# A change to a kernel

A Trainium2 kernel in Tile. Each change is traced through the code before it is run; then its result is given, and at the end why.

## The inputs

From the reference program:

~~~python
D_MODEL = 1024
BATCH = 1
SEQ = 1024
DEPTH = 1
ML_HEADS = 4
ML_DIM = 64
ML_WIDTH = ML_HEADS * ML_DIM
ML_CHUNK = 64
CONV_W = 4
DA_HEADS = 4
DA_QK_DIM = 32
DA_V_DIM = 2 * DA_QK_DIM
DA_WIDTH = DA_HEADS * DA_V_DIM
NSA_HEADS = 8
NSA_GROUPS = 2
NSA_REP = NSA_HEADS // NSA_GROUPS
NSA_DIM = 64
NSA_WIDTH = NSA_HEADS * NSA_DIM
NSA_KV = NSA_GROUPS * NSA_DIM
CMP_BLOCK = 32
CMP_STRIDE = 16
CMP_HIDDEN = 4 * NSA_DIM
SEL_BLOCK = 64
SEL_TOPK = 16
WINDOW = 512
Q_BLOCK = 128
D_MIX = ML_WIDTH + DA_WIDTH + NSA_WIDTH
D_FF = 4 * D_MODEL
EPS = 1e-6
FORCE_SCORE = 1e4
IN_SIZES = (ML_WIDTH, ML_WIDTH, ML_WIDTH, ML_WIDTH, ML_HEADS, ML_HEADS,
            2 * DA_HEADS * DA_QK_DIM, 2 * DA_HEADS * DA_QK_DIM, DA_WIDTH,
            NSA_WIDTH, NSA_KV, NSA_KV, NSA_KV, NSA_KV, NSA_KV, NSA_KV, 3 * NSA_HEADS)
IN_COLS = sum(IN_SIZES)
kernel_name = 'hybrid_mlstm_diffattn_nsa_block'
F32 = jnp.float32
_drawn_inputs = setup_inputs
def setup_inputs(seed: int = 0) -> dict:
    key = jax.random.key(seed)
    ks = jax.random.split(key, 18)
    def nrm(k, shape, scale):
        return jax.random.normal(k, shape, F32) * scale
    x = nrm(ks[0], (BATCH, SEQ, D_MODEL), 1.0)
    norm1 = 1.0 + nrm(ks[1], (DEPTH, D_MODEL), 0.02)
    w_in = nrm(ks[2], (DEPTH, D_MODEL, IN_COLS), D_MODEL ** -0.5)
    ml_conv = nrm(ks[3], (DEPTH, CONV_W, 2 * ML_WIDTH), CONV_W ** -0.5)
    ig_bias = nrm(ks[4], (DEPTH, ML_HEADS), 0.1)
    fg_bias = jnp.linspace(3.0, 6.0, ML_HEADS, dtype=F32)[None, :] + nrm(ks[5], (DEPTH, ML_HEADS), 0.01)
    ml_gate_bias = jnp.concatenate([ig_bias, fg_bias], axis=-1)
    ml_norm = 1.0 + nrm(ks[6], (DEPTH, ML_WIDTH), 0.02)
    da_lambda = nrm(ks[7], (DEPTH, 4, DA_QK_DIM), 0.1)
    da_norm = 1.0 + nrm(ks[8], (DEPTH, DA_WIDTH), 0.02)
    nsa_pe = nrm(ks[9], (DEPTH, 2, CMP_BLOCK, NSA_DIM), 0.1)
    nsa_w1 = nrm(ks[10], (DEPTH, 2, CMP_BLOCK * NSA_DIM, CMP_HIDDEN), (CMP_BLOCK * NSA_DIM) ** -0.5)
    nsa_w2 = nrm(ks[11], (DEPTH, 2, CMP_HIDDEN, NSA_DIM), CMP_HIDDEN ** -0.5)
    w_out = nrm(ks[12], (DEPTH, D_MIX, D_MODEL), D_MIX ** -0.5)
    norm2 = 1.0 + nrm(ks[13], (DEPTH, D_MODEL), 0.02)
    w_ff1 = nrm(ks[14], (DEPTH, D_MODEL, D_FF), D_MODEL ** -0.5)
    w_ff2 = nrm(ks[15], (DEPTH, D_FF, D_MODEL), D_FF ** -0.5)
    final_norm = 1.0 + nrm(ks[16], (D_MODEL,), 0.02)
    return {'x': x, 'norm1': norm1, 'w_in': w_in, 'ml_conv': ml_conv, 'ml_gate_bias': ml_gate_bias,
            'ml_norm': ml_norm, 'da_lambda': da_lambda, 'da_norm': da_norm, 'nsa_pe': nsa_pe,
            'nsa_w1': nsa_w1, 'nsa_w2': nsa_w2, 'w_out': w_out, 'norm2': norm2,
            'w_ff1': w_ff1, 'w_ff2': w_ff2, 'final_norm': final_norm}
def setup_inputs(seed=0):
    import zlib
    import numpy as np
    out = dict(_drawn_inputs(seed))
    spreads = {}
    factors = {'ml_norm': 83.631,
     'da_norm': 110.864,
     'nsa_pe': 38.638,
     'norm2': 12.252,
     'final_norm': 23.56,
     'nsa_w1': 3.465,
     'nsa_w2': 2.956}
    for name, (base, spread) in spreads.items():
        noise = np.random.default_rng([zlib.crc32(name.encode()), seed]).standard_normal(out[name].shape)
        drawn = base * np.exp(spread * noise) if base else spread * noise
        out[name] = jnp.asarray(drawn.astype(out[name].dtype))
    for name, factor in factors.items():
        out[name] = (out[name] * factor).astype(out[name].dtype)
    return out
~~~

## The kernel

This version passes the check below. Parts that the changes do not touch are left out, as marked.

~~~python
import math
from contextlib import ExitStack
import concourse.bass as bass
import concourse.tile as tile
from concourse import mybir
from concourse._compat import with_exitstack
F32 = mybir.dt.float32
F32R = mybir.dt.float32r
BF16 = mybir.dt.bfloat16
AF = mybir.ActivationFunctionType
ALU = mybir.AluOpType
AX = mybir.AxisListType
PSUM = bass.MemoryType.PSUM
P = 128
S = 1024
D = 1024
NT = S // P
KT = D // P
# ... lines 19 to 21 left out
LAM_INIT = 0.8 - 0.6 * math.exp(-0.3 * 0)
C_MLQ, C_MLK, C_MLV, C_MLO, C_MLI = 0, 256, 512, 768, 1024
C_DAQ, C_DAK, C_DAV = 1032, 1288, 1544
C_NSQ, C_KC, C_VC, C_KS, C_VS, C_KW, C_VW, C_NSG = 1800, 2312, 2440, 2568, 2696, 2824, 2952, 3080
# ... lines 26 to 49 left out
):
# ... lines 51 to 53 left out
    w_in_r = w_in[0].rearrange("(kt p) c -> p kt c", p=P)
    w_out_r = w_out[0].rearrange("(kt p) c -> p kt c", p=P)
    w1_r = w_ff1[0].rearrange("(kt p) c -> p kt c", p=P)
    w2_r = w_ff2[0].rearrange("(kt p) c -> p kt c", p=P)
    def rows_bc(src, n, off=0):
# ... lines 59 to 68 stand in the diff
    def unit(name, shape=(P, 1024), dt=F32):
        v = up.tile([P, UW], dt, tag="u", name=name)[:, 0:math.prod(shape[1:])]
        return v.rearrange("p (a b) -> p a b", a=shape[1]) if len(shape) == 3 else v
    groups = {}
    turns = {}
    def bank(name, shape=(P, 512), tag="d"):
# ... lines 75 to 77 left out
        return mm.tile(list(shape), F32, tag=f"p{i}", name=name, bufs=1)
# ... lines 79 to 82 left out
    def merge(*streams):
        done = [0.0] * len(streams)
        pos = [0] * len(streams)
        total = [sum(c for c, _ in st) / w for st, w in streams]
        while True:
            live = [i for i, (st, _) in enumerate(streams) if pos[i] < len(st)]
            if not live:
                return
            i = min(live, key=lambda z: done[z] / max(total[z], 1e-9))
            c, fn = streams[i][0][pos[i]]
            pos[i] += 1
            done[i] += c
            fn()
    def merged(*streams):
        res = []
        def rec(c, fn):
            return c, (lambda: res.append((c, fn)))
        merge(*[([rec(c, fn) for c, fn in st], w) for st, w in streams])
        return res
    def small(name, n, dt=F32, p=P, bufs=None):
        return sm.tile([p, n], dt, tag=name, name=name, bufs=bufs)
    def hi_lo(src, hi, lo, scale=1.0):
        nc.scalar.activation(hi, src, AF.Copy, scale=scale)
# ... lines 106 to 109 left out
    ident = const.tile([P, P], F32, name="ident")
# ... lines 111 to 117 left out
    def rstd_of(name, ss, n, width):
        v = small(name + "_v", n)
        nc.vector.tensor_scalar(v, ss, 1.0 / width, EPS, op0=ALU.mult, op1=ALU.add)
        r = small(name + "_r", n)
        nc.gpsimd.tensor_tensor(r, v, mhalf[:, :n], op=ALU.pow)
        return r
    def norm_pre(name, xt, g_bc, t):
        junk = unit(f"{name}_j{t}")
        ss = small("n_ss", 1)
# ... lines 127 to 130 left out
    def norm_post(name, xs, dst_hi, dst_lo, t):
        h, tt = t // 4, t % 4
        for z in range(2):
            pt = bank(f"{name}_pt{t}_{z}", (P, 4, P))
            for k in range(4):
                kt = 4 * z + k
                nc.tensor.transpose(pt[:, k, :], xs[:, kt * P:(kt + 1) * P], ident)
            for u in range(2):
                hi = dst_hi[h][2 * z + u][:, :, tt * P:(tt + 1) * P]
                lo = dst_lo[h][2 * z + u][:, :, tt * P:(tt + 1) * P]
# ... lines 141 to 152 left out
    nc.sync.dma_start(g1, rows_bc(norm1, D))
    def T_mov(tiles, kt, h):
        return tiles[h][kt // 2][:, kt % 2, :]
    def T_stat(tiles, kt, t):
        tt = t % 4
        return tiles[t // 4][kt // 2][:, kt % 2, tt * P:(tt + 1) * P]
    NA = 264
    o_sb = [unit(f"o{i}", (P, 4, 256)) for i in range(2)]
# ... lines 161 to 173 stand in the diff
        def load():
            st["raw"] = [unit(f"{name}_raw{q}", (P, 4, NA)) for q in range(2)]
            for q in range(2):
                o = 0
                for c0, c in cols:
                    nc.sync.dma_start(st["raw"][q][:, :, o:o + c], w_in_r[:, 4 * q:4 * q + 4, c0:c0 + c])
                    o += c
        def split():
            st["w"] = [], []
            for q in range(2):
                wh = unit(f"{name}_hi{q}", (P, 4, NA), F32R)
                wl = unit(f"{name}_lo{q}", (P, 4, NA), F32R)
                hi_lo(st["raw"][q][:, :, 0:n], wh[:, :, 0:n], wl[:, :, 0:n])
                if g0 is not None:
                    hi_lo(wg[:, 4 * q:4 * q + 4, g0:g0 + 8], wh[:, :, n:n + 8], wl[:, :, n:n + 8])
                st["w"][0].append(wh)
                st["w"][1].append(wl)
        def tok(t):
            wh, wl = st["w"]
            pt = bank(f"{name}_p{t}")
            i = 0
            for kt in range(KT):
                for a, b in ((hTh, wh), (hTl, wh), (hTh, wl)):
                    nc.tensor.matmul(pt[:, :NA], T_stat(a, kt, t), b[kt // 4][:, kt % 4, :], start=(i == 0), stop=(i == 23))
                    i += 1
            evac(t, pt)
        return [(0.1, load), (0.1, split)] + [(2.7, lambda t=t: tok(t)) for t in range(NT)]
# ... lines 201 to 206 left out
    def evC(t, pt):
# ... lines 208 to 211 left out
    def evD(t, pt):
# ... lines 213 to 224 left out
    pB = proj_tok("pB", [(C_MLV, 256)], 0, evB)
# ... lines 226 to 229 left out
    for t in range(NT):
# ... lines 231 to 234 left out
        if t + 2 < NT:
            xs.append(norm_pre("n1", xts[t + 2], g1, t + 2))
        if t == 5:
            pB[0][1]()
        if t == 7:
            pB[1][1]()
        pA[2 + t]()
# ... lines 242 to 252 stand in the diff
            wh, wl = st["w"]
            pt = bank(f"{name}_p{h}")
            i = 0
            for kt in range(KT):
                for a, b in ((wh, hTh), (wl, hTh), (wh, hTl)):
                    nc.tensor.matmul(pt, a[:, kt, :], T_mov(b, kt, h), start=(i == 0), stop=(i == 23))
                    i += 1
            evac(h, pt)
        return [(0.1, load), (0.1, split), (5.2, lambda: half(0)), (5.2, lambda: half(1))]
    def run(tasks):
        for _, fn in tasks:
            fn()
    def ahead(groups, done=0):
        res = []
        for i, g in enumerate(groups):
            if i == 0:
                res += g[done:2]
                if len(groups) > 1:
                    res.append(groups[1][0])
            body = list(g[2:])
            nxt = []
            if i + 1 < len(groups):
                nxt.append((max(1, len(body) // 2) - 1, groups[i + 1][1]))
            if i + 2 < len(groups):
                nxt.append((max(1, len(body) // 2) - 1, groups[i + 2][0]))
            for z, tsk in enumerate(body):
                res += [f for at, f in nxt if at == z]
                res.append(tsk)
        return res
    cw = const.tile([P, 4, 4], F32, name="cw")
    with nc.allow_non_contiguous_dma("conv weights"):
        for j in range(4):
# ... lines 285 to 292 stand in the diff
            cv = unit(f"mlqk{j}")
            nc.vector.tensor_scalar(cv, zp, cw[:, j, 3:4], None, op0=ALU.mult)
            for d in range(1, 4):
                nc.vector.scalar_tensor_tensor(cv[:, d:S], zp[:, 0:S - d], cw[:, j, 3 - d:4 - d], cv[:, d:S],
                                               op0=ALU.mult, op1=ALU.add)
# ... lines 298 to 315 stand in the diff
                            pattern=[[1, P]], channel_multiplier=-1)
    NR = NT * 4
    identr = mlp.tile([NR, NR], F32R, name="identr", bufs=1)
    nc.vector.tensor_copy(identr, ident[0:NR, 0:NR])
    par = mlp.tile([NR, 2, 64], F32, name="par", bufs=1)
    nc.vector.tensor_reduce(par[:, :, 0:1], ident[0:NR, 0:NR].rearrange("p (n a) -> p a n", a=2), axis=AX.X, op=ALU.add)
    nc.vector.tensor_copy(par[:, :, 1:64], par[:, :, 0:1].to_broadcast([NR, 2, 63]))
    msk = mlp.tile([NR, 2 * NT], F32, name="msk", bufs=1)
    nc.vector.tensor_reduce(msk, ident[0:NR, 0:NR].rearrange("p (n a) -> p n a", a=2), axis=AX.X, op=ALU.add)
    def mrow(name, n=P, p=NR, dt=F32):
        return mlp.tile([p, n], dt, name=name, bufs=1)
# ... lines 327 to 369 left out
        p1 = bank("mlp1", tag="pre")
# ... lines 371 to 377 left out
    def pre_weights():
        p2 = bank("mlp2", tag="pre")
# ... lines 380 to 385 left out
        nc.vector.tensor_tensor(bT, bT, cmf, op=ALU.add)
        nc.scalar.activation(bT, bT, AF.Exp, scale=-1.0)
    def pre_cols():
        pcol = bank("mlcol", tag="pre")
        for i, rows in enumerate((er, uT, bT)):
            nc.tensor.transpose(pcol[:, i * NR:(i + 1) * NR], rows, ident[0:NR, 0:NR])
        nc.vector.tensor_copy(cols.rearrange("p a c h -> p (a c h)"), pcol[:, 0:3 * NR])
        nc.vector.tensor_scalar(cols[:, 1], cols[:, 1], 0.125, None, op0=ALU.mult)
# ... lines 394 to 401 stand in the diff
    def ml_a(c):
        ck = slice(c * P, (c + 1) * P)
        pa = [bank(f"mla{c}_{a}", (P, 4, P), "ma") for a in range(2)]
        for h in range(4):
            nc.tensor.matmul(pa[h % 2][:, 2 + h // 2, :], identr[:, 4 * c + h:4 * c + h + 1].to_broadcast([NR, P]), cm,
# ... lines 407 to 428 left out
    def ml_b(c):
# ... lines 430 to 463 left out
        den = small("mlden", 4)
        nc.vector.scalar_tensor_tensor(den, num[:, :, 64], -1.0, num[:, :, 64], op0=ALU.mult, op1=ALU.max)
        nc.vector.tensor_tensor(den, den, cols[:, 2, c, :], op=ALU.max)
        nc.vector.reciprocal(den, den)
        y = mlp.tile([P, 256], F32, tag="y", name=f"mly{c}", bufs=2)
        nc.vector.tensor_tensor(y.rearrange("p (h d) -> p h d", h=4), num[:, :, 0:64],
# ... lines 470 to 477 stand in the diff
            ml_tasks.append((2.0, lambda c=c: ml_a(c + 1)))
        ml_tasks.append((2.2, lambda c=c: ml_b(c)))
    def proj_staged(nm, c0, dst, scale):
        d = {}
        def ev(h, pt):
            if h == 0:
                d["h"], d["l"] = unit(nm + "_sh", dt=F32R), unit(nm + "_sl", dt=F32R)
            hs = slice(512 * h, 512 * h + 512)
            hi_lo(pt, d["h"][:, hs], d["l"][:, hs], scale)
            if h == 1:
                nc.sync.dma_start(dst(0), f32(d["h"]))
                nc.sync.dma_start(dst(1), f32(d["l"]))
        return proj_T(nm, c0, ev)
    KH, KL = {}, {}
    def proj_keys(br, c0):
        bi = "sw".index(br)
        def ev(h, pt):
            if h == 0:
# ... lines 496 to 502 stand in the diff
                o = slice(64 - 64 * g, 128 - 64 * g)
                nc.scalar.copy(KH[br, g][r, hs], pt[r, :])
                nc.scalar.copy(KH[br, g][o, hs], pt[r, :])
                nc.vector.tensor_tensor(KL[br, g][0:64, hs], pt[r, :], f32(KH[br, g][r, hs]), op=ALU.subtract)
        return proj_T("k" + br, c0, ev)
    raws = {}
    def proj_cmp(nm, c0):
        def ev(h, pt):
            if h == 0:
                raws[nm] = [unit(f"{nm}T{g}") for g in range(2)]
            for g in range(2):
                dst = raws[nm][g]
                r = slice(64 * g, 64 * g + 64)
                eng = nc.scalar.copy if g == 0 else nc.vector.tensor_copy
                eng(dst[0:64, 512 * h:512 * h + 512], pt[r, :])
                if h == 0:
                    eng(dst[64:128, 0:511], pt[r, 1:512])
                else:
# ... lines 521 to 527 stand in the diff
    vcs = const.tile([P, 2, 2, 64], F32, name="vcs")
    def cmp_setup():
        nc.sync.dma_start(w2c, nsa_w2[0].rearrange("v (k p) d -> p v k d", p=P))
        pe_raw = unit("pe_raw")[0:32, 0:P]
        nc.sync.dma_start(pe_raw, nsa_pe[0].rearrange("v (a b) d -> (v a) (b d)", b=2))
        pe_ps = bank("pe_ps", tag="pre")
        nc.tensor.transpose(pe_ps[:, 0:32], pe_raw, ident[0:32, 0:32])
        nc.vector.tensor_copy(pe2.rearrange("p a b -> p (a b)"), pe_ps[:, 0:32])
        nc.gpsimd.memset(vcs, 0.0)
    def compress(v, nm):
        st = {}
        w1v = nsa_w1[0, v].rearrange("(a p) f -> p a f", p=P)
        def part(a4):
            if a4 == 0:
                st["pb"] = bank(f"cmp{nm}", tag="pre")
                st["w"] = []
                for i in range(2):
                    st["w"].append(unit(f"w1{nm}{i}", (P, 4, 256)))
                    nc.sync.dma_start(st["w"][i], w1v[:, 4 * i:4 * i + 4, :])
            elif a4 < 3:
                st["w"].append(unit(f"w1{nm}{a4 + 1}", (P, 4, 256)))
                nc.sync.dma_start(st["w"][a4 + 1], w1v[:, 4 * a4 + 4:4 * a4 + 8, :])
# ... lines 550 to 556 stand in the diff
                    nc.vector.tensor_scalar(blk[:, g * NCB:(g + 1) * NCB], src[:, o:o + NCB, (2 * a) % 16],
                                            pe2[:, v, a:a + 1], None, op0=ALU.add)
                nc.tensor.matmul(pb[0:2 * NCB, 0:256], blk, w1t[:, aa, :], start=(a == 0), stop=(a == 15))
        def fin():
            pb = st["pb"]
            gl_ = unit(f"gelu{nm}")
            hid, hb, g_t = (gl_[0:2 * NCB, 256 * i:256 * i + 256] for i in range(3))
            nc.scalar.copy(hb, pb[0:2 * NCB, 0:256])
# ... lines 565 to 576 left out
            po = bank(f"cmpo{nm}", tag="pre")
# ... lines 578 to 589 left out
            else:
                for g in range(2):
                    for m in range(2):
                        nc.tensor.matmul(po[0:NCB, g * 64:(g + 1) * 64],
                                         hid[:, m * 2 * NCB + g * NCB:m * 2 * NCB + (g + 1) * NCB],
                                         w2c[:, 1, m, :], start=(m == 0), stop=(m == 1))
                for r in range(2):
                    nc.vector.tensor_scalar(vcs[64 * r:64 * r + NCB, r].rearrange("p g d -> p (g d)"),
# ... lines 598 to 617 stand in the diff
    mlstk.close()
    mdiag = const.tile([P, P], BF16, name="mdiag")
    nc.gpsimd.memset(mdiag, 0.0)
    nc.gpsimd.affine_select(out=mdiag, in_=mdiag, compare_op=ALU.is_ge, fill=NEG, base=0,
                            pattern=[[-1, P]], channel_multiplier=1)
    mtail = const.tile([P, P], BF16, name="mtail")
    nc.gpsimd.memset(mtail, 0.0)
    nc.gpsimd.affine_select(out=mtail, in_=mtail, compare_op=ALU.is_gt, fill=NEG, base=0,
                            pattern=[[1, P]], channel_multiplier=-1)
    mcmp = const.tile([P, NT, 64], BF16, name="mcmp")
    nc.gpsimd.memset(mcmp, 0.0)
    nc.gpsimd.affine_select(out=mcmp, in_=mcmp, compare_op=ALU.is_ge, fill=NEG, base=-31,
# ... lines 630 to 645 stand in the diff
        lam_s = small("lam_s", 2, bufs=1)
        nc.vector.tensor_reduce(lam_s, lp, axis=AX.X, op=ALU.add)
        nc.scalar.activation(lam_s, lam_s, AF.Exp)
        nc.vector.tensor_tensor(nlam, lam_s[:, 1:2], lam_s[:, 0:1], op=ALU.subtract)
        nc.vector.tensor_scalar(nlam, nlam, -LAM_INIT, None, op0=ALU.add)
    dk = {}
    def da_keys(j):
        for jj in range(4):
            K = unit(f"dK{j}{jj}", dt=F32R)
            for b in range(2):
                src = da_d[1, j, b, 32 * jj:32 * jj + 32, :]
                nc.sync.dma_start(f32(K[64 * b:64 * b + 64]), bass.AP(tensor=src.tensor, offset=src.offset,
# ... lines 658 to 664 stand in the diff
                                                                 ap=[[S, 32], [32 * S, 4], [1, P]]))
        st["Q"] = Q
    def da_score(j, qt, hh, st):
        kl = P * (qt + 1)
        if hh == 0:
            st["rden"] = small("da_rden", 2, bufs=4)
            st["att"] = []
        dens = small("da_den", 4, bufs=4)
        ps_ = []
        for m in range(2):
            mp_ = 4 * j + 2 * hh + m
            Q, K = st["Q"][:, 2 * hh + m, :], dk[mp_]
            nm = small("da_nm", 2, bufs=8)
            s_ = []
            for z, n0 in enumerate(range(0, kl, 512)):
                n1 = min(n0 + 512, kl)
                b = bank(f"das{mp_}_{qt}_{z}", tag="ds")
                nc.tensor.matmul(b[:, 0:n1 - n0], Q, K[:, n0:n1], start=True, stop=(n1 < kl))
                if n1 == kl:
                    nc.tensor.matmul(b[:, n1 - n0 - P:n1 - n0], identb, mdiag, start=False, stop=True)
                nc.vector.tensor_reduce(nm[:, z:z + 1], b[:, 0:n1 - n0], axis=AX.X, op=ALU.max, negate=True)
# ... lines 686 to 692 stand in the diff
            ps_.append(p_)
        if kl > 512:
            nc.vector.tensor_tensor(dens[:, 0:2], dens[:, 0:2], dens[:, 2:4], op=ALU.add)
        rden = st["rden"]
        nc.vector.reciprocal(rden[:, hh:hh + 1], dens[:, 0:1])
        cf = small("da_cf", 1, bufs=4)
        nc.vector.reciprocal(cf, dens[:, 1:2])
        nc.vector.scalar_tensor_tensor(cf, cf, dens[:, 0:1], nlam, op0=ALU.mult, op1=ALU.mult)
        nc.vector.scalar_tensor_tensor(ps_[0][:, :kl], ps_[1][:, :kl], cf[:, 0:1], ps_[0][:, :kl],
                                       op0=ALU.mult, op1=ALU.add)
        st["att"].append(ps_[0])
    def da_pv(j, qt, k0, st):
        n = min(4, qt + 1 - k0)
        if k0 == 0:
            st["po"] = bank(f"dao{j}_{qt}", tag="po")
        aT = []
        for hh in range(2):
# ... lines 710 to 716 stand in the diff
            kt = k0 + k
            for hh in range(2):
                h = 2 * j + hh
                nc.tensor.matmul(st["po"][64 * hh:64 * hh + 64, 0:P], dav[kt // 4][:, kt % 4, h * 64:(h + 1) * 64],
# ... lines 721 to 738 stand in the diff
        prev = None
        for qt in range(NT):
            st = sts[qt]
            sc_t = [(0.12 * (qt + 1) + 0.2, lambda qt=qt, hh=hh, st=st: da_score(j, qt, hh, st)) for hh in range(2)]
            if qt + 1 < NT:
                sc_t.insert(0, (0.1, lambda qt=qt: da_query(j, qt + 1, sts[qt + 1])))
            tasks += sc_t if prev is None else merged((sc_t, 1.0), (prev, 1.0))
            prev = [(0.44 * min(4, qt + 1 - k0), lambda qt=qt, k0=k0, st=st: da_pv(j, qt, k0, st))
                    for k0 in range(0, qt + 1, 4)] + [(0.1, lambda qt=qt, st=st: da_fin(j, qt, st))]
        return tasks + prev
    set_banks(d=(0, 1), ds=(2, 3, 4, 5), dt=(6,), po=(7,))
# ... lines 750 to 759 stand in the diff
            src = nq_d[z, 0, :, qt * P:(qt + 1) * P]
            nc.sync.dma_start(f32(dst), bass.AP(tensor=src.tensor, offset=src.offset,
                                                ap=[[S, 64], [64 * S, 8], [1, P]]))
        st["QS"], st["M2"] = QS, M2
        st["nm"] = small("ns_nm", 16, bufs=3)
        st["nm2"] = small("ns_nm2", 16, bufs=3)
        st["cf"] = small("ns_cf", 24, bufs=4)
    def ns_cmp(qt):
        st = ns_st[qt]
# ... lines 769 to 773 left out
            nc.tensor.matmul(o, st["QS"][:, h, :], kcs_h[:, g, :], start=True, stop=False)
            nc.tensor.matmul(o, st["QS"][:, h, :], kcs_l[:, g, :], start=False, stop=False)
            nc.tensor.matmul(o, identb, mcmp[:, qt, :], start=False, stop=True)
# ... lines 777 to 783 stand in the diff
                                 accum_out=dn[:, h:h + 1])
        nc.vector.tensor_scalar(dn, dn, 1e-30, None, op0=ALU.max)
        nc.vector.reciprocal(dn, dn)
        nc.vector.tensor_tensor(dn, dn, gt[:, :, 0], op=ALU.mult)
        nc.vector.tensor_tensor(pc, pc, dn[:, :, None].to_broadcast([P, 8, 64]), op=ALU.mult)
# ... lines 789 to 795 stand in the diff
            nc.tensor.matmul(py[:, h * 64:(h + 1) * 64], pcT[:, h // 2, :], vcs[:, h % 2, h // 4, :],
                             start=True, stop=True)
        nc.scalar.copy(st["y"], py)
    def ns_range(br, qt):
        k0 = 0 if br == "s" else max(0, qt - 4)
        return k0, qt + 1 - k0
    def ns_max(qt):
        st = ns_st[qt]
        tasks = []
        for bi, br in enumerate(("s", "w")):
            k0, nk = ns_range(br, qt)
            kl = nk * P
            for pi, off in enumerate(range(0, kl, 512)):
                w = min(512, kl - off)
                nb = 512 // w
                def piece(h0, bi=bi, br=br, pi=pi, off=off, w=w, nb=nb, k0=k0, kl=kl):
# ... lines 812 to 823 left out
                    dst = (st["nm"] if pi == 0 else st["nm2"])[:, 8 * bi + h0:8 * bi + h0 + n]
                    nc.vector.tensor_reduce(dst, mx_[:, 0:n * w].rearrange("p (h k) -> p h k", h=n), axis=AX.X,
                                            op=ALU.max, negate=True)
                    if pi == 1 and h0 + n >= 8:
                        a = st["nm"][:, 8 * bi:8 * bi + 8]
                        nc.vector.tensor_tensor(a, a, st["nm2"][:, 8 * bi:8 * bi + 8], op=ALU.min)
                for h0 in range(0, 8, nb):
                    tasks.append((0.42 * w * min(nb, 8) / 1000.0 + 0.05, lambda h0=h0, f=piece: f(h0)))
# ... lines 832 to 838 stand in the diff
        tasks.append((0.15, rows))
        return [(0.05, lambda: ns_q(qt))] + tasks + [(3.5, lambda: ns_cmp(qt))]
    def ns_attn(qt):
        st = ns_st[qt]
        units = [(bi, br, k) for bi, br in enumerate(("s", "w")) for k in range(ns_range(br, qt)[1])]
        tasks = []
# ... lines 845 to 851 stand in the diff
                nc.tensor.matmul(s_, KL[br, g][0:66, ks], st["M2"][0:66, gs, :], start=True, stop=False)
                nc.tensor.matmul(s_, KH[br, g][:, ks], st["QS"][:, gs, :], start=False, stop=True)
                nc.scalar.activation(pT[:, g, :], s_, AF.Exp)
            pv = pT.rearrange("p g (r q) -> p (g r) q", r=4)
            if k == nk - 1:
                nc.gpsimd.affine_select(out=pv, in_=pv, compare_op=ALU.is_ge, fill=0.0, base=0,
# ... lines 858 to 862 left out
        def pv_(bi, br, k):
            k0, nk = ns_range(br, qt)
            kt = k0 + k
            pT = st["p", br, k]
            if k == 0:
                st["o", br] = bank(f"nso{br}{qt}", tag="ot")
            for g in (1, 0):
                c0 = P * bi + 64 * g
# ... lines 871 to 888 stand in the diff
            tasks.append((0.9, lambda u=u: score(*u)))
            if i > 0:
                tasks.append((0.9, lambda u=units[i - 1]: pv_(*u)))
        tasks.append((0.9, lambda u=units[-1]: pv_(*u)))
        return tasks
    def ns_fin(qt):
        st = ns_st[qt]
# ... lines 896 to 903 stand in the diff
            nc.tensor.transpose(pt[:, r, :], dsb[:, r, :], ident)
        cf = st["cf"][:, 0:16].rearrange("p (b g r) -> p b g r", b=2, g=2)
        nc.vector.reciprocal(cf, pt.rearrange("p r (b g z) -> p b g r z", b=2, g=2)[:, :, :, :, 0])
        for bi in range(2):
            nc.vector.tensor_tensor(cf[:, bi], cf[:, bi], gt[:, :, :, 1 + bi], op=ALU.mult)
        y = st["y"]
        for bi, br in enumerate(("s", "w")):
# ... lines 911 to 942 stand in the diff
            po = bank(f"wo{part}_{t}_{n}", tag="d")
            i = 0
            for k in range(4):
                for a, b in ((0, 0), (4, 0), (0, 1)):
                    nc.tensor.matmul(po, m_[:, a + k, :], wo[4 * part + k][b][:, ns_], start=(i == 0), stop=(i == 11))
                    i += 1
            nc.vector.tensor_tensor(x2[t][:, ns_], x2[t][:, ns_], po, op=ALU.add)
    def wo_tasks(part, ts):
# ... lines 951 to 954 left out
    set_banks(st=(0, 1), ot=(2,), ch=(3,), mx=(4,), ds=(5, 6), dt=(5, 6), po=(7,))
# ... lines 956 to 963 left out
    for qt in range(NT):
# ... lines 965 to 972 left out
    set_banks(st=(0, 1), ot=(2,), ch=(3,), mx=(4, 5), d=(6, 7))
    later = [sum((fills[q] for q in range(DQ + 1)), [])] + [fills[q] for q in range(DQ + 1, NT)]
    for qt in range(DQ, NT):
# ... lines 976 to 982 left out
    nc.sync.dma_start(g2, rows_bc(norm2, D))
    for t in range(NT):
        xs = norm_pre("n2", x2[t], g2, t)
        if t % 4 == 0:
            for q in range(4):
# ... lines 988 to 1015 stand in the diff
    def ff1(c, w):
        res = []
        for m in range(2):
            ah = unit(f"ah{c}_{m}", dt=F32R)
            al = unit(f"al{c}_{m}", dt=F32R)
            for h in range(2):
                pt = bank(f"ff1_{c}_{m}_{h}")
                i = 0
                for kt in range(KT):
                    wh, wl = (w[kt // 4][z][:, kt % 4, m * P:(m + 1) * P] for z in range(2))
# ... lines 1026 to 1029 left out
                r_ = ffp.tile([P, 512], F32, tag="fr", name=f"fr{c}{m}{h}", bufs=3)
# ... lines 1031 to 1062 left out
    for t in range(NT):
        junk = unit(f"fj{t}")
        ss = small("n_ss", 1)
# ... lines 1066 to 1072 left out
def kernel(**inputs):
# ... lines 1074 to 1080 left out
    for name in _INS:
        a = _np.ascontiguousarray(inputs[name])
        arrays[f"in_{name}_dram"] = a
        args.append(nc.dram_tensor(f"in_{name}_dram", a.shape, _mybir.dt.from_np(a.dtype), kind="ExternalInput").ap())
    for i, (shape, dtype) in enumerate(_OUTS):
        dt = _mybir.dt.from_np(_np.dtype(dtype))
        args.append(nc.dram_tensor(f"out_{i}_dram", shape, dt, kind="ExternalOutput").ap())
# ... lines 1088 to 1091 left out
~~~

## The check

Each version is built for the chip and then run in the instruction-level simulator with its race detector on. The run must end, and the outputs must be finite and agree with the reference within bounds. A version can fail by a data race, a semaphore race, a deadlock, NaN or inf, wrong values, a read of memory that it has not written, or a refusal by the build. The simulator fills memory that was never written with NaN and refuses most reads of bytes that still belong to an earlier tile. Tile gives a tile its slot at its first write; tiles of one tag take their slots in the order in which the code first writes them, while other ready work may be reordered; a deadlock over slots is found when the kernel is built. The race detector takes semaphore waits and drains, with what follows from them, as order. Queue order serves between TensorE's matmuls and transposes, except in the row-tile case below; on another engine it does not order a compute instruction's write after an earlier compute instruction's read, whatever the distance. It also counts as data races, when nothing orders them, two engines on one PSUM bank and 32-partition quadrant, reads included; two matmuls from different row tiles of one tiling mode into one bank and quadrant; and two Pool instructions in which different Q7 cores both read or both write the same 16 partitions, the cores being counted from each operand's start partition. A wait on an engine's compute instruction covers its earlier compute instructions. Most reads of SBUF or PSUM bytes last written under another tensor's name are refused, padding included.

## Change 1, to the kernel above

~~~diff
--- before.py
+++ after.py
@@ -59,10 +59,10 @@
         return bass.AP(tensor=src.tensor, offset=src.offset + off, ap=[[0, P], [1, n]])
     const = ctx.enter_context(tc.tile_pool(name="const", bufs=1))
     sm = ctx.enter_context(tc.tile_pool(name="sm", bufs=3))
-    up = ctx.enter_context(tc.tile_pool(name="up", bufs=37))
+    up = ctx.enter_context(tc.tile_pool(name="up", bufs=32))
     mm = ctx.enter_context(tc.tile_pool(name="mm", bufs=6, space=PSUM))
     dr = ctx.enter_context(tc.tile_pool(name="dr", bufs=1, space=bass.MemoryType.DRAM))
-    ymd_d = dr.tile([S, 512], F32, name="ymd_d")
+    mix_d = dr.tile([2, S, 512], F32, name="mix_d")
     da_d = dr.tile([2, 2, 2, P, S], F32, name="da_d")
     nq_d = dr.tile([2, 4, P, S], F32, name="nq_d")
     UW = 1056
@@ -161,13 +161,15 @@
     dav, vsw = [], []
     gif = const.tile([P, NT, 8], F32, name="gif")
     gns = const.tile([P, NT, 24], F32, name="gns")
+    wstk = ExitStack()
+    wT = wstk.enter_context(tc.tile_pool(name="wT", bufs=2))
     mlstk = ExitStack()
     mlp = mlstk.enter_context(tc.tile_pool(name="mlp", bufs=2, side="right"))
     vaug = mlp.tile([P, NT, 4, 65], F32, name="vaug", bufs=1)
     nc.gpsimd.memset(vaug[:, :, :, 64:65], 1.0)
     gb = const.tile([P, 8], F32, name="gb")
     nc.sync.dma_start(gb, rows_bc(ml_gate_bias, 8))
-    wg = const.tile([P, KT, 24], F32, name="wg")
+    wg = mlp.tile([P, KT, 24], F32, name="wg", bufs=1)
     def proj_tok(name, cols, g0, evac):
         st = {}
         n = sum(c for _, c in cols)
@@ -242,11 +244,11 @@
     def proj_T(name, c0, evac):
         st = {}
         def load():
-            st["raw"] = unit(f"{name}_raw", (P, KT, P))
+            st["raw"] = wT.tile([P, KT, P], F32, tag="raw", name=f"{name}_raw", bufs=2)
             nc.sync.dma_start(st["raw"], w_in_r[:, :, c0:c0 + P])
         def split():
-            wh = unit(f"{name}_hi", (P, KT, P), F32R)
-            wl = unit(f"{name}_lo", (P, KT, P), F32R)
+            wh = wT.tile([P, KT, P], F32R, tag="hi", name=f"{name}_hi", bufs=2)
+            wl = wT.tile([P, KT, P], F32R, tag="lo", name=f"{name}_lo", bufs=2)
             hi_lo(st["raw"], wh, wl)
             st["w"] = wh, wl
         def half(h):
@@ -285,8 +287,11 @@
             nc.sync.dma_start(cw[:, j, :], ml_conv[0].rearrange("w (j p) -> p j w", p=P)[:, j, :])
     mlqk = []
     def ml_conv_silu(j):
-        zp = unit(f"zp{j}")
+        z_ = []
         def ev(h, pt):
+            if h == 0:
+                z_.append(unit(f"zp{j}"))
+            zp = z_[0]
             nc.scalar.copy(zp[:, 512 * h:512 * h + 512], pt)
             if h == 0:
                 return
@@ -298,18 +303,16 @@
             nc.scalar.activation(cv, cv, AF.Silu)
             mlqk.append(cv)
         return proj_T(f"pml{j}", C_MLQ + P * j, ev)
-    gmix = const.tile([P, 512], F32, name="gmix")
-    nc.sync.dma_start(gmix[:, 0:256], rows_bc(ml_norm, 256))
-    nc.sync.dma_start(gmix[:, 256:512], rows_bc(da_norm, 256))
-    nc.vector.tensor_scalar(gmix[:, 256:512], gmix[:, 256:512], 1.0 - LAM_INIT, None, op0=ALU.mult)
-    def head_norm(name, sq, y, dst, goff):
+    gml = mlp.tile([P, 256], F32, name="gml", bufs=1)
+    nc.sync.dma_start(gml, rows_bc(ml_norm, 256))
+    def head_norm(name, sq, y, dst, gain, n):
         nc.vector.tensor_tensor(sq, y, y, op=ALU.mult)
-        ss = small(name + "_hs", 4)
-        nc.vector.tensor_reduce(ss, sq.rearrange("p (h d) -> p h d", h=4), axis=AX.X, op=ALU.add)
-        r = rstd_of("h", ss, 4, 64)
-        y3 = y.rearrange("p (h d) -> p h d", h=4)
-        nc.vector.tensor_tensor(y3, y3, r[:, :, None].to_broadcast([P, 4, 64]), op=ALU.mult)
-        nc.gpsimd.tensor_tensor(dst, y, gmix[:, goff:goff + 256], op=ALU.mult)
+        ss = small(name + "_hs", n)
+        nc.vector.tensor_reduce(ss, sq.rearrange("p (h d) -> p h d", h=n), axis=AX.X, op=ALU.add)
+        r = rstd_of(name, ss, n, 64)
+        y3 = y.rearrange("p (h d) -> p h d", h=n)
+        nc.vector.tensor_tensor(y3, y3, r[:, :, None].to_broadcast([P, n, 64]), op=ALU.mult)
+        nc.gpsimd.tensor_tensor(dst, y, gain, op=ALU.mult)
     tri = mlp.tile([P, P], F32, name="tri", bufs=1)
     nc.gpsimd.memset(tri, 1.0)
     nc.gpsimd.affine_select(out=tri, in_=tri, compare_op=ALU.is_ge, fill=0.0, base=0,
@@ -394,8 +397,10 @@
         nc.vector.tensor_scalar(msk, msk, er[:, P - 1:P], None, op0=ALU.mult)
         nc.tensor.matmul(pcol[:, 128:128 + 2 * NT], par.rearrange("p a m -> p (a m)"), msk, start=True, stop=True)
         nc.vector.tensor_copy(slast.rearrange("p c j -> p (c j)"), pcol[:, 128:128 + 2 * NT])
+    pC = proj_tok("pC", [(C_DAV, 256)], 8, evC)
+    pD = proj_tok("pD", [(C_VS, P), (C_VW, P)], 16, evD)
     pre = [(1.0, f) for f in (pre_gates, pre_cumsum, pre_rows, pre_stab, pre_weights, pre_cols)]
-    merge((ahead([pB] + [ml_conv_silu(j) for j in range(4)], done=2), 1.0), (pre, 1.0))
+    merge((ahead([pB, pC, pD] + [ml_conv_silu(j) for j in range(4)], done=2), 1.0), (pre, 2.0))
     mlq, mlk = mlqk[:2], mlqk[2:]
     cst = [None]
     ml_st = {}
@@ -470,8 +475,8 @@
                                 den[:, :, None].to_broadcast([P, 4, 64]), op=ALU.mult)
         nc.vector.tensor_tensor(y, y, o_sb[c // 4][:, c % 4, :], op=ALU.mult)
         yv = o_sb[c // 4][:, c % 4, :]
-        head_norm("ml", mlp.tile([P, 256], F32, tag="sq", name=f"mlsq{c}", bufs=1), y, yv, 0)
-        nc.sync.dma_start(ymd_d[c * P:(c + 1) * P, 0:256], yv)
+        head_norm("ml", mlp.tile([P, 256], F32, tag="sq", name=f"mlsq{c}", bufs=1), y, yv, gml, 4)
+        nc.sync.dma_start(mix_d[0, c * P:(c + 1) * P, 0:256], yv)
     ml_tasks = [(2.0, lambda: ml_a(0))]
     for c in range(NT):
         if c + 1 < NT:
@@ -496,7 +501,7 @@
                 for g in range(2):
                     KH[br, g] = unit(f"KH{br}{g}", dt=F32R)
                     KL[br, g] = unit(f"KL{br}{g}", dt=F32R)
-                    nc.gpsimd.tensor_copy(KL[br, g][64:96, :], ident[64:96, 64 + bi:65 + bi].to_broadcast([32, S]))
+                    nc.vector.tensor_copy(KL[br, g][64:96, :], ident[64:96, 64 + bi:65 + bi].to_broadcast([32, S]))
             hs = slice(512 * h, 512 * h + 512)
             for g in range(2):
                 r = slice(64 * g, 64 * g + 64)
@@ -521,7 +526,7 @@
                     eng(dst[64:128, 511:1023], pt[r, :])
         return proj_T(nm, c0, ev)
     NCB = 63
-    w2c = const.tile([P, 2, 2, 64], F32, name="w2c")
+    w2c = mlp.tile([P, 2, 2, 64], F32, name="w2c", bufs=1)
     pe2 = const.tile([P, 2, 16], F32, name="pe2")
     kcs_h = const.tile([P, 2, 64], F32R, name="kcs_h")
     kcs_l = const.tile([P, 2, 64], F32R, name="kcs_l")
@@ -550,7 +555,7 @@
             pb, w1t = st["pb"], st["w"][a4]
             for aa in range(4):
                 a = 4 * a4 + aa
-                blk = small("blk", 2 * NCB)
+                blk = mlp.tile([P, 2 * NCB], F32, tag="blk", name=f"blk{nm}{a}", bufs=3)
                 for g in range(2):
                     src = raws[nm][g].rearrange("p (c s) -> p c s", s=16)
                     o = (2 * a) // 16
@@ -598,20 +603,18 @@
                                             po[0:NCB, 0:P], 0.5, None, op0=ALU.mult)
         return [(1.8, lambda a4=a4: part(a4)) for a4 in range(4)] + [(0.5, fin)]
     cmp_setup()
-    pC = proj_tok("pC", [(C_DAV, 256)], 8, evC)
-    pD = proj_tok("pD", [(C_VS, P), (C_VW, P)], 16, evD)
     das = {(n, j): proj_staged(f"da{n}{j}", c0 + P * j, lambda z, n=n, j=j: da_d["qk".index(n), j, z],
                                32.0 ** -0.5 if n == "q" else 1.0) for j in range(2) for n, c0 in (("q", C_DAQ), ("k", C_DAK))}
     nqs = [proj_staged(f"nq{j}", C_NSQ + P * j, lambda z, j=j: nq_d[z, j], 0.125) for j in range(4)]
     kds = [proj_keys("s", C_KS), proj_keys("w", C_KW)]
     gk, gv = proj_cmp("kc", C_KC), proj_cmp("vc", C_VC)
-    fill = [gk, pC, gv, pD, das["q", 0], das["k", 0], das["q", 1], das["k", 1]]
+    fill = [gk, gv, das["q", 0], das["k", 0], das["q", 1], das["k", 1]]
     tk = ahead(fill + nqs + kds)
-    cut_k, cut_v = tk.index(gk[-1]) + 1, tk.index(gv[-1]) + 1
-    cut_d, cut_e = tk.index(pD[-1]) + 1, tk.index(das["k", 1][-1]) + 1
+    cut_k, cut_v, cut_d = (tk.index(g[-1]) + 1 for g in (gk, das["q", 0], das["k", 1]))
     tx = tk[:cut_k] + merged((tk[cut_k:cut_v], 1.0), (compress(0, "kc"), 1.0))
-    tx += merged((tk[cut_v:cut_d], 1.0), (compress(1, "vc"), 1.0)) + tk[cut_d:cut_e]
-    tq = tk[cut_e:]
+    cut_e = tk.index(das["q", 1][-1]) + 1
+    tx += merged((tk[cut_v:cut_e], 1.0), (compress(1, "vc"), 1.0)) + tk[cut_e:cut_d]
+    tq = tk[cut_d:]
     set_banks(d=(0, 1), ma=(2, 3), mn=(4, 5), mk=(6,), pre=(7,))
     run(tx[:5])
     merge((tx[5:], 1.0), (ml_tasks, 1.1))
@@ -630,16 +633,18 @@
                             pattern=[[P, NT], [-16, 64]], channel_multiplier=1)
     ones32 = const.tile([P, 32], F32, name="ones32")
     nc.vector.memset(ones32, 1.0)
-    wstk = ExitStack()
-    wk = wstk.enter_context(tc.tile_pool(name="wk", bufs=2, side="right"))
-    def half(name, shape, dt=F32):
-        return wk.tile(shape, dt, tag="h", name=name, bufs=9)
-    yda = []
+    dstk = ExitStack()
+    wkd = dstk.enter_context(tc.tile_pool(name="wkd", bufs=2, side="right"))
+    gda = wkd.tile([P, 256], F32, name="gda", bufs=1)
+    nc.sync.dma_start(gda, rows_bc(da_norm, 256))
+    nc.vector.tensor_scalar(gda, gda, 1.0 - LAM_INIT, None, op0=ALU.mult)
+    def dtile(name, shape, tag, dt=F32):
+        return wkd.tile(shape, dt, tag=tag, name=name, bufs={"big": 5, "hd": 3, "dq": 2}[tag])
     nlam = const.tile([P, 1], F32, name="nlam")
     def da_lam():
-        lam_in = half("lam_in", [P, P], F32)
+        lam_in = dtile("lam_in", [P, P], "hd")
         nc.sync.dma_start(lam_in, rows_bc(da_lambda, P))
-        lam_p = half("lam_p", [P, P], F32)
+        lam_p = dtile("lam_p", [P, P], "hd")
         l4 = lam_in.rearrange("p (a d) -> p a d", a=4)
         lp = lam_p[:, 0:64].rearrange("p (a d) -> p a d", a=2)
         nc.vector.tensor_tensor(lp, l4[:, 0:4:2, :], l4[:, 1:4:2, :], op=ALU.mult)
@@ -658,7 +663,7 @@
                                                                      ap=[[0, 2], [S, 32], [1, S]]))
             dk[4 * j + jj] = K
     def da_query(j, qt, st):
-        Q = half(f"dQ{j}_{qt}", [P, 4, P], F32R)
+        Q = dtile(f"dQ{j}_{qt}", [P, 4, P], "dq", F32R)
         for i in range(4):
             src = da_d[0, j, i % 2, :, qt * P:(qt + 1) * P]
             nc.sync.dma_start(f32(Q[32 * i:32 * i + 32]), bass.AP(tensor=src.tensor, offset=src.offset,
@@ -686,7 +691,7 @@
                 s_.append((b, n0, n1))
             if len(s_) == 2:
                 nc.vector.tensor_tensor(nm[:, 0:1], nm[:, 0:1], nm[:, 1:2], op=ALU.min)
-            p_ = wk.tile([P, S], F32, tag="big", name=f"dap{mp_}_{qt}", bufs=5) if j == 0 else unit(f"dap{mp_}_{qt}")
+            p_ = dtile(f"dap{mp_}_{qt}", [P, S], "big")
             for z, (b, n0, n1) in enumerate(s_):
                 nc.scalar.activation(p_[:, n0:n1], b[:, 0:n1 - n0], AF.Exp, bias=nm[:, 0:1],
                                      accum_out=dens[:, 2 * z + m:2 * z + m + 1])
@@ -710,7 +715,7 @@
             pt = bank(f"daT{j}_{qt}_{k0}_{hh}", tag="dt")
             for k in range(n):
                 nc.tensor.transpose(pt[:, k * P:(k + 1) * P], st["att"][hh][:, (k0 + k) * P:(k0 + k + 1) * P], ident)
-            a_ = half(f"daPT{j}_{qt}_{k0}_{hh}", [P, 512], F32)
+            a_ = dtile(f"daPT{j}_{qt}_{k0}_{hh}", [P, 512], "hd")
             nc.scalar.copy(a_[:, :n * P], pt[:, :n * P])
             aT.append(a_)
         for k in range(n):
@@ -721,18 +726,14 @@
                                  aT[hh][:, k * P:(k + 1) * P], start=(kt == 0), stop=(kt == qt))
     def da_fin(j, qt, st):
         po = st["po"]
-        oT = half(f"daoT{j}_{qt}", [P, P], F32)
+        oT = dtile(f"daoT{j}_{qt}", [P, P], "hd")
         nc.scalar.copy(oT, po[:, 0:P])
         nc.tensor.transpose(po[:, P:2 * P], oT, ident)
-        if j == 0 and qt % 4 == 0:
-            yda.append(unit(f"yda{qt // 4}", (P, 4, 256)))
-        yv = yda[qt // 4][:, qt % 4, :]
-        nc.vector.tensor_tensor(yv[:, j * P:(j + 1) * P].rearrange("p (h d) -> p h d", h=2),
-                                po[:, P:2 * P].rearrange("p (h d) -> p h d", h=2),
+        y = dtile(f"day{j}_{qt}", [P, 3, P], "hd")
+        nc.vector.tensor_tensor(y[:, 0].rearrange("p (h d) -> p h d", h=2), po[:, P:2 * P].rearrange("p (h d) -> p h d", h=2),
                                 st["rden"][:, :, None].to_broadcast([P, 2, 64]), op=ALU.mult)
-        if j == 1:
-            head_norm("da", half(f"dasq{qt}", [P, 256]), yv, yv, 256)
-            nc.sync.dma_start(ymd_d[qt * P:(qt + 1) * P, 256:512], yv)
+        head_norm("da", y[:, 1], y[:, 0], y[:, 2], gda[:, P * j:P * (j + 1)], 2)
+        nc.sync.dma_start(mix_d[0, qt * P:(qt + 1) * P, 256 + P * j:256 + P * (j + 1)], y[:, 2])
     def da_tasks(j):
         sts = [dict() for _ in range(NT)]
         tasks = [(0.1, lambda: da_query(j, 0, sts[0]))]
@@ -750,10 +751,15 @@
     da_lam()
     da_keys(0)
     merge((tq, 1.0), (da_tasks(0), 1.0))
+    wstk.close()
+    nstk = ExitStack()
+    wkn = nstk.enter_context(tc.tile_pool(name="wkn", bufs=2))
+    def ntile(name, shape, tag):
+        return wkn.tile(shape, F32, tag=tag, name=name, bufs={"pt": 3, "acc": 4, "hc": 3, "ot": 2, "y": 3}[tag])
     ns_st = [dict() for _ in range(NT)]
     def ns_q(qt):
         st = ns_st[qt]
-        st["y"] = half(f"yns{qt}", [P, 512], F32)
+        st["y"] = ntile(f"yns{qt}", [P, 512], "y")
         QS = unit(f"QS{qt}", (P, 8, P), F32R)
         M2 = unit(f"M2{qt}", (P, 8, P), F32R)
         for dst, z in ((QS[0:64], 0), (QS[64:128], 1), (M2[0:64], 0)):
@@ -777,7 +783,7 @@
         nmc = small("nmc", 8)
         nc.vector.tensor_reduce(nmc, sps.rearrange("p (h c) -> p h c", h=8), axis=AX.X, op=ALU.max, negate=True)
         nc.vector.tensor_scalar(nmc, nmc, 1e29, None, op0=ALU.min)
-        pc = half(f"pc{qt}", [P, 8, 64], F32)
+        pc = ntile(f"pc{qt}", [P, 8, 64], "hc")
         dn = small("nsd", 8, bufs=2)
         for h in range(8):
             nc.scalar.activation(pc[:, h, :], sps[:, h * 64:(h + 1) * 64], AF.Exp, bias=nmc[:, h:h + 1],
@@ -789,7 +795,7 @@
         pt = bank(f"nscT{qt}", tag="ch")
         for j in range(4):
             nc.tensor.transpose(pt[:, j * P:(j + 1) * P], pc[:, 2 * j:2 * j + 2, :].rearrange("p a c -> p (a c)"), ident)
-        pcT = half(f"pcT{qt}", [P, 4, P], F32)
+        pcT = ntile(f"pcT{qt}", [P, 4, P], "hc")
         nc.scalar.copy(pcT.rearrange("p j q -> p (j q)"), pt)
         py = bank(f"nscy{qt}", tag="ch")
         for h in range(8):
@@ -832,7 +838,7 @@
         def rows():
             pt = bank(f"nsr{qt}", tag="ch")
             nc.tensor.transpose(pt[0:16, 0:P], st["nm"], ident)
-            mr = small("ns_mr", P, F32R, 16, bufs=2)
+            mr = small("ns_mr", P, F32R, 16, bufs=1)
             nc.vector.tensor_copy(mr, pt[0:16, 0:P])
             for bi in range(2):
                 nc.sync.dma_start(f32(st["M2"][64 + bi:65 + bi, :, :]), f32(mr[8 * bi:8 * bi + 8, :]))
@@ -845,7 +851,7 @@
         def score(bi, br, k):
             k0, nk = ns_range(br, qt)
             ks = slice((k0 + k) * P, (k0 + k + 1) * P)
-            pT = wk.tile([P, 1024], F32, tag="big", name=f"nsp{br}{qt}_{k}", bufs=5).rearrange("p (g c) -> p g c", g=2)
+            pT = ntile(f"nsp{br}{qt}_{k}", [P, 1024], "pt").rearrange("p (g c) -> p g c", g=2)
             for g in range(2):
                 gs = slice(4 * g, 4 * g + 4)
                 s_ = bank(f"nst{br}{qt}_{k}_{g}", tag="st")
@@ -871,18 +877,18 @@
                 nc.tensor.matmul(st["o", br][64 * g:64 * g + 64, :], vsw[kt // 4][:, kt % 4, c0:c0 + 64], pT[:, g, :],
                                  start=(k == 0), stop=(k == nk - 1))
             if nk == 1:
-                st["acc", br] = pT
+                st["acc", br] = [pT[:, g, :] for g in range(2)]
             elif k == 1:
-                acc = unit(f"acc{br}{qt}", (P, 2, 512))
-                nc.gpsimd.tensor_tensor(acc[:, 0], st["p", br, 0][:, 0], pT[:, 0], op=ALU.add)
-                nc.vector.tensor_tensor(acc[:, 1], st["p", br, 0][:, 1], pT[:, 1], op=ALU.add)
+                acc = [ntile(f"acc{br}{qt}_{g}", [P, 512], "acc") for g in range(2)]
+                nc.gpsimd.tensor_tensor(acc[0], st["p", br, 0][:, 0], pT[:, 0], op=ALU.add)
+                nc.vector.tensor_tensor(acc[1], st["p", br, 0][:, 1], pT[:, 1], op=ALU.add)
                 st["acc", br] = acc
             elif k > 1:
                 acc = st["acc", br]
-                nc.gpsimd.tensor_tensor(acc[:, 0], acc[:, 0], pT[:, 0], op=ALU.add)
-                nc.vector.tensor_tensor(acc[:, 1], acc[:, 1], pT[:, 1], op=ALU.add)
+                nc.gpsimd.tensor_tensor(acc[0], acc[0], pT[:, 0], op=ALU.add)
+                nc.vector.tensor_tensor(acc[1], acc[1], pT[:, 1], op=ALU.add)
             if k == nk - 1:
-                oT = half(f"nsoT{br}{qt}", [P, 4, P], F32)
+                oT = ntile(f"nsoT{br}{qt}", [P, 4, P], "ot")
                 nc.scalar.copy(oT.rearrange("p r q -> p (r q)"), st["o", br])
                 st["oT", br] = oT
         for i, u in enumerate(units):
@@ -896,8 +902,8 @@
         gt = gns[:, qt, :].rearrange("p (g r b) -> p g r b", g=2, b=3)
         pd = bank(f"nsd{qt}", tag="ch")
         for i, (br, g) in enumerate((b, g) for b in ("s", "w") for g in range(2)):
-            nc.tensor.matmul(pd[32 * i:32 * i + 32, :], ones32, st["acc", br][:, g, :], start=True, stop=True)
-        dsb = half(f"dsb{qt}", [P, 4, P], F32)
+            nc.tensor.matmul(pd[32 * i:32 * i + 32, :], ones32, st["acc", br][g], start=True, stop=True)
+        dsb = ntile(f"dsb{qt}", [P, 4, P], "hc")
         nc.scalar.copy(dsb.rearrange("p r q -> p (r q)"), pd)
         pt = bank(f"nsdT{qt}", (P, 4, P), "ch")
         for r in range(4):
@@ -911,32 +917,31 @@
             pt = bank(f"nsy{br}{qt}", (P, 4, P), "ch")
             for r in range(4):
                 nc.tensor.transpose(pt[:, r, :], st["oT", br][:, r, :], ident)
-            tmp = half(f"ytmp{br}{qt}", [P, 2, 4, 64], F32)
+            tmp = ntile(f"ytmp{br}{qt}", [P, 2, 4, 64], "hc")
             nc.vector.tensor_tensor(tmp, pt.rearrange("p r (g d) -> p g r d", g=2),
                                     cf[:, bi, :, :, None].to_broadcast([P, 2, 4, 64]), op=ALU.mult)
             nc.gpsimd.tensor_tensor(y, y, tmp.rearrange("p g r d -> p (g r d)"), op=ALU.add)
+        nc.sync.dma_start(mix_d[1, qt * P:(qt + 1) * P, :], y)
         if dbg and qt in (0, 5, 7):
             dbg(f"yns{qt}", y)
     x2 = []
     wo = {}
     def wo_load(kt):
-        raw = unit(f"wor{kt}")
+        raw = dtile(f"wor{kt}", [P, 1024], "big")
         nc.sync.dma_start(raw, w_out_r[:, kt, :])
         hi, lo = unit(f"woh{kt}", dt=F32R), unit(f"wol{kt}", dt=F32R)
         hi_lo(raw, hi, lo)
         wo[kt] = hi, lo
     def wo_part(part, t):
         if part == 0:
-            src = half(f"ymd{t}", [P, 512], F32)
-            nc.sync.dma_start(src, ymd_d[t * P:(t + 1) * P, :])
             x2.append(unit(f"x2_{t}"))
             nc.sync.dma_start(x2[t], x[t * P:(t + 1) * P, :])
-        else:
-            src = ns_st[t]["y"]
+        src = dtile(f"mix{part}_{t}", [P, 512], "dq")
+        nc.sync.dma_start(src, mix_d[part, t * P:(t + 1) * P, :])
         pt = bank(f"mT{part}_{t}", (P, 4, P), "ch")
         for k in range(4):
             nc.tensor.transpose(pt[:, k, :], src[:, k * P:(k + 1) * P], ident)
-        m_ = unit(f"mT{part}_{t}", (P, 8, P), F32R)
+        m_ = dtile(f"mT{part}_{t}", [P, 8, P], "big", F32R)
         hi_lo(pt, m_[:, 0:4, :], m_[:, 4:8, :])
         for n in range(2):
             ns_ = slice(512 * n, 512 * n + 512)
@@ -988,28 +993,29 @@
                 h2h[t // 4][q] = unit(f"h2h{t // 4}_{q}", (P, 2, 512), F32R)
                 h2l[t // 4][q] = unit(f"h2l{t // 4}_{q}", (P, 2, 512), F32R)
         norm_post("n2", xs, h2h, h2l, t)
-    wstk.close()
+    nstk.close()
+    dstk.close()
     ffp = ctx.enter_context(tc.tile_pool(name="ffp", bufs=2, side="right"))
     FC = 256
     NF = DFF // FC
     def ff_load(c):
         fs = slice(c * FC, (c + 1) * FC)
-        r1 = [unit(f"f1r{c}_{i}", (P, 4, FC)) for i in range(2)]
+        r1 = [ffp.tile([P, 4, FC], F32, tag="raw", name=f"f1r{c}_{i}", bufs=4) for i in range(2)]
         res = []
         for i in range(2):
             nc.sync.dma_start(r1[i], w1_r[:, 4 * i:4 * i + 4, fs])
-            a = ffp.tile([P, 4, FC], F32R, tag="w1", name=f"f1h{c}_{i}", bufs=6)
-            b = ffp.tile([P, 4, FC], F32R, tag="w1", name=f"f1l{c}_{i}", bufs=6)
+            a = ffp.tile([P, 4, FC], F32R, tag="w1", name=f"f1h{c}_{i}", bufs=9)
+            b = ffp.tile([P, 4, FC], F32R, tag="w1", name=f"f1l{c}_{i}", bufs=9)
             hi_lo(r1[i], a, b)
             res.append((a, b))
         return res
     def ff_load2(c):
         res = []
         for i in range(2):
-            r2 = unit(f"f2r{c}_{i}")
+            r2 = ffp.tile([P, 1024], F32, tag="raw", name=f"f2r{c}_{i}", bufs=4)
             nc.sync.dma_start(r2, w2_r[:, 2 * c + i, :])
-            a = unit(f"f2h{c}_{i}", dt=F32R)
-            b = unit(f"f2l{c}_{i}", dt=F32R)
+            a = ffp.tile([P, 1024], F32R, tag="w1", name=f"f2h{c}_{i}", bufs=9)
+            b = ffp.tile([P, 1024], F32R, tag="w1", name=f"f2l{c}_{i}", bufs=9)
             hi_lo(r2, a, b)
             res.append((a, b))
         return res
~~~

### Trace

1. The hunks, in the diff's order.
 - Pools: `up` goes from 37 to 32 slots of 4224 B. DRAM `ymd_d` becomes `mix_d` [2, S, 512].
 - New left pool `wT` (raw, hi, lo, 2 slots each) holds the `proj_T` tiles. `wg`, `w2c`, `blk` and `gml` live in `mlp`.
 - `zp` is created at first evacuation. `head_norm` takes a gain tile and n.
 - `pC` and `pD` join the first `ahead`, and `pre` gets weight 2.0. The KL fill moves to VectorE. The cuts in `tk` change.
 - `wkd` (big 5, hd 3, dq 2) and `wkn` (pt 3, acc 4, hc 3, ot 2, y 3) replace `wk`. `da_fin` normalises each half with n=2.
 - `ns_mr` has one slot. acc is now two tiles. `ns_fin` writes `mix_d[1]`, and `wo_part` reads both parts from DRAM.
 - The FF raw tiles and the `ff_load2` weight tiles move to `ffp`, with raw at 4 and w1 at 9.

2. Lifetimes of the moved tiles. Is anything in `mlp` read after `mlstk.close()`? `wg` is read in `split` of pB, pC and pD, all run in the first merge. `w2c`, `blk` and `gml` are read by compress and ml tasks, all in `tx` or `ml_tasks`, merged before the close. `wT` serves `tq`, merged with `da_tasks(0)`, and `wstk.close()` follows. Each pool outlives its readers.

3. Does `pre` read gates before they exist? Weight 2.0 gives total 6/2 = 3, so `pre_gates` is emitted after the first load, as with weight 1. `wg` is 24 wide with g0 = 0, 8, 16, which matches the 24 NSA gates `gns`. C_MLO 768 plus 256 reaches C_MLI 1024, so the 264 columns 768 to 1032 fit NA = 264 in pA, whose tasks all ran earlier. After three `pre` tasks the fraction is 1.0, and the other three follow stream A. The later weight only delays them, and all are still emitted before `ml_tasks`.

4. Unit slots, first merge. hT takes 16 (2 halves × 4 × hi and lo) and `o_sb` 2. With pB weights 4 and pC raw 2 that is 24. pC's split adds 4 (28), its raws free (26), and pD's raw makes 28. In pC's body pB's weights are gone (24), then dav 2 (if units, as its [P,4,256] indexing suggests) and pD's split 4 give 30. With vsw 2 and four `mlqk` kept, 26 remain live for the ml phase.

5. Unit slots with compress. The kc raws make 28. Hand-run of the merge after `cut_k`: stream A is split, load, gv half 0, gv half 1, split, load, q0 half 0, q0 half 1 (21.2). Compress is 1.8 × 4 + 0.5. After A's first split comes part 0 with two w1 tiles (30), then gv half 0 with vc raws (32). Part 1 reuses w[0]'s slot and part 2 reuses w[1]'s. After part 2 only w[3] is live, so 31. Then q0 half 0 wants `_sh` and `_sl`: 33 of 32.

6. Is that a deadlock? `_sl` waits for w[3] or a kc raw, both released by part 3. Part 3 writes first only `blk`, which has its own tag, and matmuls into bank `pb`, already held. It takes no unit slot and reads nothing of das q0. Ready work of another tag can be placed ahead, so part 3 runs and frees the slot. This is a stall, not a cycle. In the vc phase the kc raws are gone, so 28 + 2 + 2 = 32 fits.

7. Unit slots in `tq` with `da_tasks(0)`: hT 16, dav 2, vsw 2, dK 4 = 24. KH/KL for "s" and "w" add 8, making at most 32. The nq staging pair ends with its own DMA, which needs none of the later keys, and `dap` now comes from `big`. It closes within the limit.

8. `wT`: `ahead` puts split(i+1) before body(i), so hi(i) and hi(i+1) fill two slots. Load(i+2) follows split(i+1), so raw needs two at most.

9. `wkd`. big: two `att` of the previous qt, then p0 and p1 make 4. p1 ends with its combine, so the hh=1 pair fits in 5. dq: Q(qt) and Q(qt+1). Q(qt+2) comes after all scores of qt. Could a `mix` tile come between? `wo_part` uses bank tag "d", absent from the second `set_banks` that has ds/dt/po and present in the next, which lacks ds, so wo follows the da scores. hd: two aT, or oT and y, each released by its own function's work. `y` [P,3,P] is 1536 B in 2048 B slots.

10. `wkn`. pt: s0, s1, s2 are live when pv(s1) adds s0 and s1, so three suffice. At qt=0 the two pT stay until `ns_fin(0)`. acc: 2 branches × 2 groups = 4, until `ns_fin(qt)`. A deadlock would need `ns_fin(qt)` emitted after acc tiles of qt+1. The lines that place it are left out. pc, pcT, dsb and tmp are each transient in 3. y lives from `ns_cmp(qt)` to `ns_fin(qt)`, in 3.

11. Space. DA phase: 135168 + 24576 + 30720 + 1024 = 191488 B, below the old 195200. NSA phase: 135168 + 31744 + wkn 36864 = 203776 B, leaving 9216 B of about 212992 for const and sm. Visible const: ident 512, identb 256, gif 256, gns 768, vcs 1024, kcs 1024, mcmp 1024, masks 512, and smaller ones, near 5.8 KB. Visible sm is near 3 KB with `ns_mr` 512. The rest is hidden, so the total is tight and cannot be formed. The ml phase grows about 2 KB over the old. FF: ffp's visible 59392 + 135168 = 194560 B fits.

12. Operands and ordering. The KL fill on VectorE is SBUF to SBUF at partitions 64:96, legal. `mix_d[0]` columns 0:256 come from ml, and 256+128j from `da_fin`. `mix_d[1]` is written by `ns_fin`. Tile tracks these DRAM tile writes, and its waits satisfy the Trainium skill's DMA page, where only the completion semaphore orders a dependent DMA. `acc[0]` on Pool and `acc[1]` on VectorE are separate tiles. Every `st["acc", br][g]` reader was updated, including nk == 1. For `head_norm`, `rstd_of` slices `mhalf[:, :n]` with n 2 or 4.

13. Values. With n=2, each 64-wide head is normalised over itself, the same as four heads at once. Gain `gda[:, P*j:P*(j+1)]` matches heads 2j and 2j+1. In FF, w1 9 shares two loaders. A blocked load waits on `ff1`/`ff2` work that takes other tags, as far as printed.

14. Weighing. No fault is certain. The open points are NSA-phase space and the hidden place of `ns_fin`. The riskiest new access is `wo_part`'s read of `mix_d`, closed by the tracked writes in `da_fin`, `ml_b` and `ns_fin`. The forecast is a pass, with a build refusal for space or a slot deadlock as the alternatives.

Verdict before the run: it passes the check (chance of passing: 72 in 100).

### Result

The version passed the check.

## Why change 1 passed

A near version deadlocked:

~~~text
DeadlockException: Deadlock detected!
Tile f2l0_1_8229 (needed by I-8231, InstTensorTensor from kernel.py::107) is waiting for a slot of tag 'u' of pool 'up' (bufs=32); all of that tag's slots are held by ah0_0_8084, ah0_1_8146, al0_0_8085, al0_1_8147, f2h0_0_8222, f2h0_1_8228, f2l0_0_8223, f2r0_1_8226, h2h0_0_7851, h2h0_1_7853, h2h0_2_7855, h2h0_3_7857, h2h1_0_7963, h2h1_1_7965, h2h1_2_7967, h2h1_3_7969, h2l0_0_7852, h2l0_1_7854, h2l0_2_7856, h2l0_3_7858, h2l1_0_7964, h2l1_1_7966, h2l1_2_7968, h2l1_3_7970, x2_0_5744, x2_1_5826, x2_2_5935, x2_3_6039, x2_4_6156, x2_5_6240, x2_6_6393, x2_7_6615.
[cut]
~~~

From that version to this one:

~~~diff
--- before.py
+++ after.py
@@ -1001,10 +1001,10 @@
     def ff_load(c):
         fs = slice(c * FC, (c + 1) * FC)
-        r1 = [unit(f"f1r{c}_{i}", (P, 4, FC)) for i in range(2)]
+        r1 = [ffp.tile([P, 4, FC], F32, tag="raw", name=f"f1r{c}_{i}", bufs=4) for i in range(2)]
         res = []
         for i in range(2):
             nc.sync.dma_start(r1[i], w1_r[:, 4 * i:4 * i + 4, fs])
-            a = ffp.tile([P, 4, FC], F32R, tag="w1", name=f"f1h{c}_{i}", bufs=6)
-            b = ffp.tile([P, 4, FC], F32R, tag="w1", name=f"f1l{c}_{i}", bufs=6)
+            a = ffp.tile([P, 4, FC], F32R, tag="w1", name=f"f1h{c}_{i}", bufs=9)
+            b = ffp.tile([P, 4, FC], F32R, tag="w1", name=f"f1l{c}_{i}", bufs=9)
             hi_lo(r1[i], a, b)
             res.append((a, b))
@@ -1013,8 +1013,8 @@
         res = []
         for i in range(2):
-            r2 = unit(f"f2r{c}_{i}")
+            r2 = ffp.tile([P, 1024], F32, tag="raw", name=f"f2r{c}_{i}", bufs=4)
             nc.sync.dma_start(r2, w2_r[:, 2 * c + i, :])
-            a = unit(f"f2h{c}_{i}", dt=F32R)
-            b = unit(f"f2l{c}_{i}", dt=F32R)
+            a = ffp.tile([P, 1024], F32R, tag="w1", name=f"f2h{c}_{i}", bufs=9)
+            b = ffp.tile([P, 1024], F32R, tag="w1", name=f"f2l{c}_{i}", bufs=9)
             hi_lo(r2, a, b)
             res.append((a, b))
~~~

The near version ran out of `up` slots in the feed-forward phase; the pool has 32 slots. `x2` holds 8 and `h2h`/`h2l` hold 16, so 24 stay taken; chunk 0's `ah`/`al` make 28.

In the near version `ff_load2` drew its raw and split tiles from `unit`. The message lists those 28 plus `f2h0_0`, `f2l0_0`, `f2h0_1` and `f2r0_1`: 32. `f2l0_1` waits for a slot. Its first write is the InstTensorTensor named, likely the subtract in `hi_lo` (lines left out), which also reads `f2r0_1`, so that raw cannot be released first. Of the other holders, `ah`/`al`, `f2h`/`f2l` and `x2` are likely inputs or accumulators of `ff2` work that needs the weights, and `h2h`/`h2l` are inputs of `ff1` work. The message states that every slot of the tag is held; that the waiting write stands before any release is inferred from the code.

Here `r2` uses tag `raw` (`bufs=4`), and `a`, `b` use tag `w1` (`bufs=9`), both in `ffp`. One chunk needs 4 w1 tiles from `ff_load` and 4 from `ff_load2`, 8 of 9; four raws fit 4. `up` then carries 24 plus 4 `ah`/`al` per chunk, 32 even with two chunks live. The run shows that the build finds no cycle. Either hunk applied alone was not run.

On a chip. No chip run of this version is shown, and a pass in the simulator leaves that open.

The trace in hindsight. The forecast was right. Step 13 came nearest: it saw that "w1 9 shares two loaders" but never counted `up` in this phase (24 + 4, and 32 with the near version's tiles), so the main risk was closed by assertion. One statement in step 2 is false: the `split` of pB does not run in the first merge. It runs in the norm loop, at `if t == 7: pB[1][1]()`, and `ahead(..., done=2)` skips it. This is still before `mlstk.close()`, so the step's conclusion holds. Steps 5 and 6 counted `up` correctly in the compress phases, including the 33-of-32 demand that is only a stall, and the byte totals of step 11 recompute. Steps 4, 10, 11 and 13 rested on left-out lines: `evC`, the place of `ns_fin`, the hidden const tiles, and the `ff2` schedule. The result settles the NSA-phase space doubt and the `ns_fin` slot doubt.

To carry over. When a change shrinks a shared slot pool, count the tag's live tiles in every later phase as well, and ask whether the raw source of a hi/lo split holds a slot that its own lo tile needs.
